# A change to a kernel

A Trainium2 kernel in Tile for eight cores. Each change is traced through the code before it is run; then its result is given, and at the end why.

## The inputs

From the reference program:

~~~python
D_MODEL = 2048
BATCH = 1
SEQ = 512
DEPTH = 1
GRID_W = 64
CTX_LEN = 256
N_MIXERS = 4
NORM_EPS = 1e-6
D_FF = 4 * D_MODEL
N_ADA = 6
FNO_GROUPS = 4
GMLP_CHUNK = 128
GMLP_HEADS = 16
GMLP_WIDTH = D_MODEL
DIFF_HEADS = 8
DIFF_HEAD_DIM = D_MODEL // DIFF_HEADS // 2
DIFF_BLOCK_Q = 128
ROPE_THETA = 10000.0
GLA_HEADS = 4
GLA_DK = D_MODEL // 2
GLA_DV = D_MODEL
GLA_DK_HEAD = GLA_DK // GLA_HEADS
GLA_DV_HEAD = GLA_DV // GLA_HEADS
GLA_GATE_RANK = 16
GLA_TAU = 16.0
GLA_CHUNK = 64
GLA_IN = 2 * GLA_DK + 2 * GLA_DV + 2 * GLA_GATE_RANK
kernel_name = 'hybrid_interleaved_fourier_gmlp_diffattn_gla_dit'
_drawn_inputs = setup_float32
def setup_float32(seed: int = 0) -> dict:
    key = jax.random.key(0)
    keys = iter(jax.random.split(key, 32))
    f32 = jnp.float32
    d = D_MODEL
    def nrm(shape, scale):
        return jax.random.normal(next(keys), shape, f32) * scale
    def gain(shape):
        return 1.0 + 0.05 * jax.random.normal(next(keys), shape, f32)
    n_a, n_b, n_c, n_d = (_layer_count(m) for m in range(N_MIXERS))
    return {
        'x': nrm((BATCH, SEQ, d), 1.0),
        'c': nrm((BATCH, d), 1.0),
        'ctx': nrm((BATCH, CTX_LEN, d), 1.0),
        'c_ctx': nrm((d,), 1.0),
        'w_ada': nrm((DEPTH, d, N_ADA * d), 0.5 * d ** -0.5),
        'b_ada': nrm((DEPTH, N_ADA * d), 0.02),
        'g_norm_mix': gain((DEPTH, d)),
        'g_norm_ffn': gain((DEPTH, d)),
        'w_ffn_in': nrm((DEPTH, d, D_FF), d ** -0.5),
        'w_ffn_out': nrm((DEPTH, D_FF, d), D_FF ** -0.5),
        'g_final': gain((d,)),
        'fno_w_out': nrm((n_a, d, d), d ** -0.5),
        'gmlp_w_in': nrm((n_b, d, 2 * GMLP_WIDTH), d ** -0.5),
        'gmlp_ln_g': gain((n_b, GMLP_WIDTH)),
        'gmlp_ln_b': nrm((n_b, GMLP_WIDTH), 0.02),
        'gmlp_w_s': nrm((n_b, GMLP_HEADS, GMLP_CHUNK, GMLP_CHUNK), GMLP_CHUNK ** -0.5),
        'gmlp_b_s': gain((n_b, GMLP_HEADS, GMLP_CHUNK)),
        'gmlp_w_out': nrm((n_b, GMLP_WIDTH, d), GMLP_WIDTH ** -0.5),
        'diff_w_in': nrm((n_c, d, 3 * d), d ** -0.5),
        'diff_lambda': nrm((n_c, 4, DIFF_HEAD_DIM), 0.1),
        'diff_subln_g': gain((n_c, 2 * DIFF_HEAD_DIM)),
        'diff_w_out': nrm((n_c, d, d), d ** -0.5),
        'gla_w_in': nrm((n_d, d, GLA_IN), d ** -0.5),
        'gla_w_gate_up': nrm((n_d, 2, GLA_GATE_RANK, GLA_DK), GLA_GATE_RANK ** -0.5),
        'gla_b_gate': nrm((n_d, 2, GLA_DK), 0.1),
        'gla_norm_g': gain((n_d, GLA_DV_HEAD)),
        'gla_w_out': nrm((n_d, GLA_DV, d), GLA_DV ** -0.5),
    }
def setup_float32(seed=0):
    import zlib
    import numpy as np
    out = dict(_drawn_inputs(seed))
    spreads = {}
    factors = {'g_norm_mix': 4.867, 'g_norm_ffn': 3.326}
    for name, (base, spread) in spreads.items():
        noise = np.random.default_rng([zlib.crc32(name.encode()), seed]).standard_normal(out[name].shape)
        drawn = base * np.exp(spread * noise) if base else spread * noise
        out[name] = jnp.asarray(drawn.astype(out[name].dtype))
    for name, factor in factors.items():
        out[name] = (out[name] * factor).astype(out[name].dtype)
    return out
def setup_inputs():
    return {k: jnp.asarray(v).astype(jnp.bfloat16) for k, v in setup_float32(0).items()}
~~~

## The kernel

This version passes the check below.

~~~python
import numpy as np
import ml_dtypes
import concourse.tile as tile
import concourse.bass as bass
from concourse import mybir
A8 = ("core_a", "core_b", "hbm")
BF = mybir.dt.bfloat16
F32 = mybir.dt.float32
ALU = mybir.AluOpType
ACTF = mybir.ActivationFunctionType
PSUM = bass.MemoryType.PSUM
N = 512
FW = 513
D = 2048
def input_shard_spec():
    return {
        "w_ffn_in": (None, None, A8),
        "w_ffn_out": (None, A8, None),
        "fno_w_out": (None, None, A8),
        "g_norm_mix": (None, A8),
        "g_norm_ffn": (None, A8),
        "g_final": (A8,),
    }
def _tables():
    s = 1.0 / np.sqrt(N)
    n = np.arange(N)[:, None].astype(np.float64)
    kc = np.arange(0, 257)[None, :]
    ks = np.arange(1, 257)[None, :]
    fn = np.concatenate([np.cos(2 * np.pi * ((n * kc) % N) / N), np.sin(2 * np.pi * ((n * ks) % N) / N)], axis=1) * s
    fn[:, 512] = 0.0
    fn = fn.reshape(4, 128, FW)[0:2].transpose(1, 0, 2).reshape(128, 2 * FW)
    wcol = np.ones((128, 1), np.float32)
    wcol[127] = 0.5
    return fn.astype(ml_dtypes.bfloat16), wcol
def kernel(tc, ins, outs):
    nc = tc.nc
    V, S, T, GP, SP = nc.vector, nc.scalar, nc.tensor, nc.gpsimd, nc.sync
    groups = [list(range(8))]
    fn_np, st_np = _tables()
    fn_d = nc.inline_tensor(fn_np, name="fn_tab")
    st_d = nc.inline_tensor(st_np, name="st_tab")
    pid = SP.partition_id()
    g512 = (pid // 2) * 512
    own = 256 * pid
    pidT = T.partition_id()
    hT = pidT % 2
    hV = V.partition_id() % 2
    hS = S.partition_id() % 2
    blkA = (pidT // 2) * 8 + 2 * (pidT % 2)
    blkB = (pidT // 2) * 8 + 2 * ((pidT + 1) % 2) + 4
    wada = ins["w_ada"][0].rearrange("(p j) (s c) -> p j s c", p=128, s=6)
    bada = ins["b_ada"][:, :].rearrange("o (s c) -> o s c", s=6)
    x2d = ins["x"][0]
    from contextlib import ExitStack
    with ExitStack() as st_:
        sb = st_.enter_context(tc.tile_pool(name="sb", bufs=1))
        ps = st_.enter_context(tc.tile_pool(name="ps", bufs=1, space=PSUM))
        hst = ExitStack()
        hd = hst.enter_context(tc.tile_pool(name="hd", bufs=1))
        def bank(i, shape, dt=F32, nm="acc"):
            return ps.tile(shape, dt, name=f"{nm}", tag=f"b{i}")
        wa1 = hd.tile([128, 16, 2, 256], BF, name="wa1")
        wga1 = hd.tile([128, 16, 256], BF, name="wga1")
        wsc2 = hd.tile([128, 16, 256], BF, name="wsc2")
        wf = hd.tile([128, 4, 4, 256], BF, name="wf")
        fn = hd.tile([128, 4, FW], BF, name="fn")
        stt = hd.tile([128, 1], F32, name="stt")
        xg = sb.tile([128, 4, N], BF, name="xg")
        gmix = hd.tile([1, 256], BF, name="gmix")
        gffn = hd.tile([1, 256], BF, name="gffn")
        c_sb = sb.tile([128, 16], BF, name="c_sb")
        em = sb.tile([128, 416], BF, name="em")
        brow = sb.tile([1, 6, 256], BF, name="brow")
        gfin = sb.tile([1, 256], BF, name="gfin")
        wsh2 = sb.tile([128, 16, 256], BF, name="wsh2", tag="w2")
        wi = sb.tile([128, 16, 1024], BF, name="wi")
        ident = em[:, 127:255]
        shiftm = em[:, 128:256]
        corner = em[:, 0:128]
        flip = em[:, 256:384]
        rsg = sb.tile([128, 8, 4], F32, name="rsg")
        adaC = sb.tile([128, 8, 4], BF, name="adaC")
        ag1A = sb.tile([128, 8, 257], BF, name="ag1A")
        ag1B = sb.tile([128, 8, 256], BF, name="ag1B")
        ag1e = sb.tile([8, 257], BF, name="ag1e")
        ssg = sb.tile([8, N], BF, name="ssg")
        h2g = [sb.tile([128, 8, N + 2], BF, name=f"h2g{j}") for j in range(2)]
        shg = sb.tile([128, 8, 2], BF, name="shg")
        rr = [sb.tile([128, 8, w], BF, name=f"rr{t}") for t, w in enumerate((256, 256, 256, 256))]
        yg = [sb.tile([128, 8, w], F32, name=f"yg{t}") for t, w in enumerate((129, 129, 129, 129))]
        shared = [rsg, adaC, ag1A, ag1B, ag1e, ssg, h2g[0], h2g[1], shg] + rr + yg
        with tc.collective(replica_groups=groups, shared_outs=[t[:] for t in shared], sems=22) as cc, \
                tc.manual_schedule():
            semi = iter(cc.sems)
            def after(d, i):
                tc.add_manual_dep(d.ins, i.ins.name, mybir.DependencyInfo(mybir.DependencyClass.Sync, mybir.DependencyReason.DATA), reason="order of loads")
            def bcast(out, in_, **kw):
                sem = next(semi)
                inc = cc.remote_dma_broadcast_einops(out, in_, remote_sem=sem, **kw)
                cc.wait_inc(sem, inc, acquire=[out])
            bulk = []
            def load(out, in_, gate=None, window=1 << 20):
                d = SP.dma_start(out=out, in_=in_)
                total = 0
                for prev, size in reversed(bulk):
                    total += size
                    if total >= window:
                        after(d, prev)
                        break
                if gate is not None:
                    after(d, gate)
                bulk.append((d, 2 * int(np.prod(out.shape))))
            wfv = ins["fno_w_out"][0].rearrange("(g t p) c -> p g t c", g=4, t=4)
            S.dma_start(out=c_sb[:], in_=ins["c"][0].rearrange("(p j) -> p j", p=128))
            S.dma_start(out=stt[:], in_=st_d[:, :])
            GP.dma_start(out=gmix[:], in_=ins["g_norm_mix"][:, :])
            GP.dma_start(out=gffn[:], in_=ins["g_norm_ffn"][:, :])
            GP.dma_start(out=gfin[:], in_=ins["g_final"][:].rearrange("(o c) -> o c", o=1))
            GP.dma_start(out=brow[:], in_=bada[:, :, bass.ds(256 * GP.partition_id(), 256)])
            load(fn[:, 0:2], fn_d[:, :].rearrange("p (t k) -> p t k", t=2))
            load(wf[:, 0], wfv[:, 0])
            load(wf[:, 1], wfv[:, 1])
            load(xg[:], x2d.rearrange("(t p) c -> p t c", p=128)[:, :, bass.ds(g512, N)])
            for g in range(2, 4):
                load(wf[:, g], wfv[:, g])
            for q in range(4):
                for s_i in range(2):
                    load(wa1[:, 4 * q:4 * q + 4, s_i], wada[:, 4 * q:4 * q + 4, s_i, bass.ds(own, 256)])
            def load_a2(w_t, s_i, q, n, **kw):
                load(w_t[:, 4 * q:4 * q + 4 * n], wada[:, 4 * q:4 * q + 4 * n, s_i, bass.ds(own, 256)], **kw)
            load_a2(wsc2, 4, 0, 2)
            load_a2(wsc2, 4, 2, 2)
            dmy = sb.tile([128, N], BF, name="dmy")
            V.memset(dmy[:], 0.0)
            epsc = sb.tile([128, 1], F32, name="epsc")
            GP.memset(epsc[:], 1e-6)
            sgn = hd.tile([128, FW], BF, name="sgn")
            V.memset(sgn[:], 1.0)
            V.memset(sgn[:, 1:FW:2], -1.0)
            for t in range(2):
                V.tensor_tensor(fn[:, 2 + t], fn[:, t], sgn[:], ALU.mult)
            ones128 = hd.tile([128, 128], BF, name="ones128")
            GP.memset(ones128[:], 1.0)
            GP.memset(em[:], 0.0)
            GP.affine_select(out=ident, in_=ones128[:], pattern=[[-1, 128]], compare_op=ALU.is_equal, fill=0.0, base=0, channel_multiplier=1)
            GP.affine_select(out=flip, in_=ones128[:], pattern=[[1, 128]], compare_op=ALU.is_equal, fill=0.0, base=-127, channel_multiplier=1)
            for g in range(4):
                GP.memset(em[:, 384 + 10 * g:385 + 10 * g], float(1 / np.sqrt(N)))
            one = sb.tile([1, 1], BF, name="one")
            GP.memset(one[:], 1.0)
            onesr = sb.tile([1, 128], BF, name="onesr")
            GP.memset(onesr[:], 1.0)
            onesc = sb.tile([128, 1], BF, name="onesc")
            GP.memset(onesc[:], 1.0)
            ones8 = sb.tile([8, 128], BF, name="ones8")
            GP.memset(ones8[:], 1.0)
            qs = [hd.tile([128, 257], F32, name=f"qs{j}") for j in range(2)]
            payB = hd.tile([128, 256], BF, name="payB")
            for j in range(2):
                GP.memset(qs[j][:, 256:257], 0.0)
            GP.memset(payB[:, 0:1], 0.0)
            def spin(i, n):
                pd = bank(i, [128, N], nm="pd")
                for _ in range(n):
                    T.matmul(pd[:], lhsT=dmy[:, 0:128], rhs=dmy[:], start=True, stop=True)
            spin(7, 10)
            sc = sb.tile([128, 16], BF, name="sc")
            S.activation(sc[:], c_sb[:], ACTF.Silu)
            warm = sb.tile([1, 1], F32, name="warm")
            S.activation(warm[:], epsc[0:1], ACTF.Sqrt)
            junk = hd.tile([128, 256], BF, name="junk")
            ssp = hd.tile([128, 4], F32, name="ssp")
            xoV = xg[:, :, bass.ds(256 * hV, 256)]
            junk2 = hd.tile([128, 256], BF, name="junk2")
            xoS = xg[:, :, bass.ds(256 * hS, 256)]
            for t in range(2):
                V.scalar_tensor_tensor(junk[:], xoV[:, t], 1.0, xoV[:, t], ALU.mult, ALU.mult, accum_out=ssp[:, t:t + 1])
                S.activation(junk2[:], xoS[:, 2 + t], ACTF.Square, accum_out=ssp[:, 2 + t:3 + t])
            bcast(rsg[:], ssp[:], repeat="R p f -> S p R f")
            wsum = hd.tile([128, 4, 2, 256], BF, name="wsum")
            def fold_rows(g):
                V.tensor_tensor(wsum[:, g:g + 2], wf[:, g:g + 2, 0:2], wf[:, g:g + 2, 2:4], ALU.add)
                V.tensor_tensor(wsum[:, g:g + 2, 0], wsum[:, g:g + 2, 0], wsum[:, g:g + 2, 1], ALU.add)
            gh = hd.tile([128, 2, 4, 2, 256], BF, name="gh")
            gi = [0]
            todo = []
            def fold_mm(pg, gp, hh, s_i, ts):
                base = 257 * s_i + (1 - s_i) + 128 * hh
                for t in ts:
                    T.matmul(pg[:], lhsT=fn[:, t, base:base + 128], rhs=wf[:, 2 * gp:2 * gp + 2, t], start=t == 0, stop=t == 3)
            def fold(gp, hh, parts=(0, 1), ts=range(4)):
                for s_i in parts:
                    pg = bank((0, 1, 2, 7)[gi[0] % 4], [128, 2, 256], nm="pg")
                    fold_mm(pg, gp, hh, s_i, ts)
                    todo.append((pg, gp, hh, s_i))
                    gi[0] += 1
                return pg
            def unload(n):
                for _ in range(n):
                    pg, gp, hh, s_i = todo.pop(0)
                    o = gh[:, hh, 2 * gp:2 * gp + 2, s_i]
                    if s_i == 0:
                        S.activation(o, pg[:], ACTF.Copy, scale=stt[:] if hh else 1.0)
                    else:
                        V.tensor_copy(o, pg[:])
            def ada_cols(out, w_t, s_i):
                for jt in range(2):
                    for jj in range(16):
                        T.matmul(out[:, jt:jt + 1], lhsT=w_t[:, jj, 128 * jt:128 * jt + 128], rhs=sc[:, jj:jj + 1], start=jj == 0, stop=False)
                    T.matmul(out[:, jt:jt + 1], lhsT=brow[:, s_i, 128 * jt:128 * jt + 128], rhs=one[:], start=False, stop=True)
            def row_cols(out, row):
                for jt in range(2):
                    T.matmul(out[:, jt:jt + 1], lhsT=row[:, 128 * jt:128 * jt + 128], rhs=one[:], start=True, stop=True)
            fold(0, 0)
            unload(2)
            fold(0, 1)
            rs = hd.tile([128, 4], F32, name="rs")
            V.tensor_reduce(rs[:], rsg[:].rearrange("p r f -> p f r"), mybir.AxisListType.X, ALU.add)
            S.activation(rs[:], rs[:], ACTF.Sqrt, scale=1.0 / D, bias=epsc[:])
            V.reciprocal(rs[:], rs[:])
            xAr = hd.tile([128, 4, 129], BF, name="xAr")
            xBr = hd.tile([128, 4, 128], BF, name="xBr")
            xAv = xg[:, :, bass.ds(128 * hV, 129)]
            xBv = xg[:, :, bass.ds(128 * ((hS + 1) % 2) + 256, 128)]
            for t in range(4):
                V.tensor_scalar(xAr[:, t], xAv[:, t], rs[:, t:t + 1], None, ALU.mult)
                S.activation(xBr[:, t], xBv[:, t, ::-1], ACTF.Copy, scale=rs[:, t:t + 1])
            unload(2)
            fold_rows(0)
            fold(1, 0)
            unload(1)
            pu = bank(4, [128, N], nm="pu")
            pv = bank(5, [128, N], nm="pv")
            pe = bank(6, [1, 257], nm="pe")
            for t in range(4):
                T.matmul(pu[:], lhsT=xAr[:, t, 1:129], rhs=fn[:, t, 0:N], start=t == 0, stop=t == 3)
            for t in range(4):
                T.matmul(pv[:], lhsT=xBr[:, t], rhs=fn[:, t, 0:N], start=t == 0, stop=t == 3)
            xoT = xg[:, :, bass.ds(256 * hT, 256)]
            pxt = bank(0, [128, 2, N], BF, nm="pxt")
            for jt in range(2):
                for t in range(4):
                    T.transpose(pxt[:, jt, 128 * t:128 * t + 128], xoT[:, t, 128 * jt:128 * jt + 128], ident)
            xT = hd.tile([128, 2, N], BF, name="xT")
            S.activation(xT[:], pxt[:], ACTF.Copy)
            unload(1)
            pada = bank(3, [128, 16], nm="pada")
            def ada1(q):
                for i in range(4):
                    s_i, jt = i // 2, i % 2
                    col = pada[:, 4 * q + i:4 * q + i + 1]
                    if q == 0:
                        T.matmul(col, lhsT=brow[:, s_i, 128 * jt:128 * jt + 128], rhs=one[:], start=True, stop=False)
                    for jj in range(4 * q, 4 * q + 4):
                        T.matmul(col, lhsT=wa1[:, jj, s_i, 128 * jt:128 * jt + 128], rhs=sc[:, jj:jj + 1], start=jj == 4 * q and q > 0, stop=jj == 4 * q + 3)
            spin(1, 1)
            pgm = bank(7, [128, 2], nm="pgm")
            row_cols(pgm, gmix)
            gmc = hd.tile([128, 2], F32, name="gmc")
            V.tensor_copy(gmc[:], pgm[:])
            for q in range(4):
                ada1(q)
            ads = hd.tile([128, 4], F32, name="ads")
            V.tensor_reduce(ads[:], pada[:, 0:16].rearrange("p (q i) -> p i q", q=4), mybir.AxisListType.X, ALU.add)
            colp = hd.tile([128, 2, 2], BF, name="colp")
            V.tensor_copy(colp[:, :, 0], ads[:, 0:2])
            cp = V.scalar_tensor_tensor(colp[:, :, 1], ads[:, 2:4], 1.0, gmc[:], ALU.add, ALU.mult)
            bcast(adaC[:], colp[:].rearrange("p j s -> p (j s)"), repeat="R p f -> S p R f")
            for t in range(4):
                T.matmul(pe[:], lhsT=xAr[:, t, 0:1], rhs=fn[:, t, 0:257], start=t == 0, stop=t == 3)
            fold(1, 1, (1,))
            spin(1, 1)
            fold_rows(2)
            load_a2(wga1, 2, 0, 2, gate=cp)
            load_a2(wga1, 2, 2, 1)
            aC = adaC[:].rearrange("p r f -> p (r f)")
            pcol = bank(3, [128, 6], nm="pcol")
            T.matmul(pcol[:, 0:2], lhsT=shiftm, rhs=aC[:, bass.ds(blkA, 2)], start=True, stop=False)
            T.matmul(pcol[:, 0:2], lhsT=corner, rhs=aC[:, bass.ds(blkA + 2, 2)], start=False, stop=True)
            T.matmul(pcol[:, 2:4], lhsT=flip, rhs=aC[:, bass.ds(blkB, 2)], start=True, stop=True)
            T.matmul(pcol[0:1, 4:6], lhsT=ident[:, 0:1], rhs=aC[:, bass.ds(blkA, 2)], start=True, stop=True)
            mc = hd.tile([128, 4], F32, name="mc")
            m0 = hd.tile([1, 2], F32, name="m0")
            V.tensor_copy(mc[:], pcol[:, 0:4])
            V.tensor_copy(m0[:], pcol[0:1, 4:6])
            mcn = hd.tile([128, 2], F32, name="mcn")
            V.tensor_scalar(mcn[:, 0:1], mc[:, 3:4], -1.0, None, ALU.mult)
            t1 = hd.tile([128, N], F32, name="t1")
            S.activation(t1[:, 257:N], pu[:, 257:N], ACTF.Copy, scale=mc[:, 1:2])
            S.activation(t1[:, 0:257], pu[:, 0:257], ACTF.Copy, scale=mc[:, 1:2])
            payA = hd.tile([128, 257], BF, name="payA")
            paye = hd.tile([1, 257], BF, name="paye")
            pb_ = V.scalar_tensor_tensor(payB[:, 1:256], pv[:, 257:N], mcn[:, 0:1], t1[:, 257:N], ALU.mult, ALU.add)
            bcast(ag1B[:], payB[:], repeat="R p f -> S p R f")
            V.tensor_tensor(mcn[:, 1:2], mc[:, 0:1], mc[:, 2:3], ALU.add)
            V.scalar_tensor_tensor(t1[:, 0:1], mcn[:, 1:2], float(np.sqrt(N)), t1[:, 0:1], ALU.mult, ALU.add)
            pl = V.scalar_tensor_tensor(payA[:], pv[:, 0:257], mc[:, 3:4], t1[:, 0:257], ALU.mult, ALU.add)
            load_a2(wga1, 2, 3, 1, gate=pl)
            bcast(ag1A[:], payA[:], repeat="R p f -> S p R f")
            V.tensor_scalar(m0[:, 0:1], m0[:, 0:1], float(np.sqrt(N)), None, ALU.mult)
            S.activation(paye[:], pe[:], ACTF.Copy, scale=m0[:, 1:2])
            S.activation(paye[:, 0:1], pe[:, 0:1], ACTF.Identity, scale=m0[:, 1:2], bias=m0[:, 0:1])
            bcast(ag1e[:], paye[:], repeat="R p f -> S (R p) f")
            fold(1, 1, (0,))
            unload(2)
            pg0 = bank(3, [8, 256], nm="pg0")
            for g in range(4):
                T.matmul(pg0[:], lhsT=em[:, 384 + 8 * g:392 + 8 * g], rhs=wsum[:, g, 0], start=g == 0, stop=g == 3)
            g0 = hd.tile([8, 256], BF, name="g0")
            V.tensor_copy(g0[:], pg0[:])
            pa = bank(1, [128, 4], nm="pa")
            row_cols(pa[:, 2:4], gffn)
            ada_cols(pa[:, 0:2], wsc2, 4)
            gfc = hd.tile([128, 2], F32, name="gfc")
            V.tensor_copy(gfc[:], pa[:, 2:4])
            m2 = sb.tile([128, 2], F32, name="m2")
            V.scalar_tensor_tensor(m2[:], pa[:, 0:2], 1.0, gfc[:], ALU.add, ALU.mult)
            xTm = hd.tile([128, 2, N], F32, name="xTm")
            for jt in range(2):
                S.activation(xTm[:, jt], xT[:, jt], ACTF.Copy, scale=m2[:, jt:jt + 1])
            pq = [bank(4 + j, [128, 256], nm="pq") for j in range(2)]
            pp = [bank(j, [128, 257], nm="pp") for j in range(2)]
            def q_mm(jt, lo, hi):
                for r in range(lo, hi):
                    T.matmul(pq[jt][:], lhsT=gh[:, r % 2, r // 2, 1, 128 * jt:128 * jt + 128], rhs=ag1B[:, r], start=r == 0, stop=r == 7)
            def p_mm(jt):
                for r in range(8):
                    T.matmul(pp[jt][:], lhsT=gh[:, r % 2, r // 2, 0, 128 * jt:128 * jt + 128], rhs=ag1A[:, r], start=r == 0, stop=False)
                T.matmul(pp[jt][:], lhsT=g0[:, 128 * jt:128 * jt + 128], rhs=ag1e[:], start=False, stop=True)
            pga = [bank(b, [128, 1], nm="pga") for b in (3, 7)]
            def ada2(lo, hi):
                for jt in range(2):
                    for jj in range(lo, hi):
                        T.matmul(pga[jt][:], lhsT=wga1[:, jj, 128 * jt:128 * jt + 128], rhs=sc[:, jj:jj + 1], start=False, stop=jj == 15)
            for jt in range(2):
                T.matmul(pga[jt][:], lhsT=brow[:, 2, 128 * jt:128 * jt + 128], rhs=one[:], start=True, stop=False)
            ada2(0, 12)
            spin(6, 2)
            q_mm(0, 0, 8)
            S.activation(qs[0][:, 0:256], pq[0][:], ACTF.Copy)
            q_mm(1, 0, 3)
            p_mm(0)
            ada2(12, 16)
            ac = sb.tile([128, 2], F32, name="ac")
            gm = sb.tile([128, 2], F32, name="gm")
            dr = hd.tile([128, 2, N], F32, name="dr")
            dx = sb.tile([128, 2, N], BF, name="dx")
            x1T = hd.tile([128, 2, N], BF, name="x1T")
            sq = hd.tile([128, 2, N], BF, name="sq")
            h2m = hd.tile([128, 2, N], BF, name="h2m")
            wiv = ins["w_ffn_in"][0].rearrange("(r j p) f -> p j r f", j=2, p=128)
            def load_wi(jt, cq, gate=None):
                load(wi[:, 8 * jt:8 * jt + 8, 256 * cq:256 * cq + 256], wiv[:, jt, :, 256 * cq:256 * cq + 256], gate=gate)
            load_wi(0, 0, gate=pl)
            def mix(jt, hf):
                if hf == 0:
                    return V.tensor_tensor(dr[:, jt, 0:257], pp[jt][:], qs[jt][:], ALU.subtract)
                return V.tensor_tensor(dr[:, jt, 511:256:-1], pp[jt][:, 1:256], qs[jt][:, 1:256], ALU.add)
            def mod(jt, lo, hi):
                return V.scalar_tensor_tensor(h2m[:, jt, lo:hi], dr[:, jt, lo:hi], gm[:, jt:jt + 1], xTm[:, jt, lo:hi], ALU.mult, ALU.add)
            mix(0, 0)
            V.tensor_tensor(gm[:, 0:1], pga[0][:], m2[:, 0:1], ALU.mult)
            mod(0, 0, 256)
            bcast(h2g[0][:, :, 0:256], h2m[:, 0, 0:256], repeat="R p f -> S p R f")
            mix(0, 1)
            hm0 = mod(0, 256, N)
            load_wi(0, 1, gate=hm0)
            bcast(h2g[0][:, :, 256:N], h2m[:, 0, 256:N], repeat="R p f -> S p R f")
            q_mm(1, 3, 8)
            S.activation(qs[1][:, 0:256], pq[1][:], ACTF.Copy)
            p_mm(1)
            V.tensor_tensor(gm[:, 1:2], pga[1][:], m2[:, 1:2], ALU.mult)
            for jt in range(2):
                V.tensor_copy(ac[:, jt:jt + 1], pga[jt][:])
            mix(1, 0)
            mix(1, 1)
            hm = mod(1, 0, N)
            bcast(h2g[1][:, :, 0:N], h2m[:, 1], repeat="R p f -> S p R f")
            load_wi(1, 0, gate=hm)
            for jt in range(2):
                S.activation(dx[:, jt], dr[:, jt], ACTF.Copy, scale=ac[:, jt:jt + 1])
                V.tensor_tensor(x1T[:, jt], dx[:, jt], xT[:, jt], ALU.add)
                S.activation(sq[:, jt], x1T[:, jt], ACTF.Square)
            for q in range(2):
                load(wsh2[:, 8 * q:8 * q + 8], wada[:, 8 * q:8 * q + 8, 3, bass.ds(own, 256)])
            load_wi(1, 1)
            for jt in range(2):
                for cq in range(2, 4):
                    load_wi(jt, cq)
            scf = sb.tile([128, 16], F32, name="scf")
            acc = sb.tile([128, 256], F32, name="acc")
            shb = sb.tile([128, 256], BF, name="shb")
            ga2b = sb.tile([128, 256], BF, name="ga2b")
            V.tensor_copy(scf[:], sc[:])
            def colsum(out, w_t, lo, hi, last):
                for j in range(lo, hi):
                    o = out if j == last else acc
                    if j == 0:
                        V.tensor_scalar(o[:], w_t[:, j], scf[:, j:j + 1], None, ALU.mult)
                    else:
                        V.scalar_tensor_tensor(o[:], w_t[:, j], scf[:, j:j + 1], acc[:], ALU.mult, ALU.add)
            def wi_t(j, r):
                return wi[:, 8 * j + r]
            pss = bank(6, [1, N], nm="pss")
            ssrow = sb.tile([1, N], BF, name="ssrow")
            hst.close()
            tl = st_.enter_context(tc.tile_pool(name="tl", bufs=1, reuse_waits="tile"))
            wk = st_.enter_context(tc.tile_pool(name="wk", bufs=2, reuse_waits="tile"))
            wo = tl.tile([128, 8, D], BF, name="wo")
            wov = ins["w_ffn_out"][0].rearrange("(k p) d -> p k d", p=128)
            aT = tl.tile([128, 8, N], BF, name="aT")
            bcol = sb.tile([128, 8], F32, name="bcol")
            rs2 = tl.tile([128, N], F32, name="rs2")
            tts = {}
            rls = {}
            def scale_z(f, zs):
                tts[f] = tl.tile([128, N], F32, name=f"tt{f % 5}", tag=f"tt{f % 5}")
                w = N // len(zs)
                for i, z in enumerate(zs):
                    V.tensor_tensor(tts[f][:, w * i:w * i + w], z[:, 0:w], rs2[:, w * i:w * i + w], ALU.mult)
            def act_a(f):
                rls[f] = wk.tile([128, N], F32, name="rl")
                S.activation(rls[f][:], tts[f][:], ACTF.Relu, bias=bcol[:, f:f + 1])
            def act_b(f):
                V.tensor_tensor(aT[:, f], rls[f][:], rls[f][:], ALU.mult)
            zb = {f: [bank(2 * f + i, [128, 256], nm="z") for i in range(2)] for f in range(2)}
            zb[2] = [bank(4, [128, N], nm="z")]
            zb[3] = [bank(5, [128, N], nm="z")]
            def z_mm(f, j, i=None):
                for ii in range(len(zb[f])) if i is None else (i,):
                    w = N // len(zb[f])
                    for r in range(8):
                        T.matmul(zb[f][ii][:], lhsT=wi_t(j, r)[:, 128 * f:128 * f + 128], rhs=h2g[j][:, r, w * ii:w * ii + w], start=j == 0 and r == 0, stop=j == 1 and r == 7)
            def bias(fs, b):
                pb = bank(b, [128, 8], nm="pb")
                for ff in fs:
                    for jj in range(2):
                        for r in range(8):
                            T.matmul(pb[:, ff:ff + 1], lhsT=wi_t(jj, r)[:, 128 * ff:128 * ff + 128], rhs=shg[:, r, jj:jj + 1],
                                     start=jj == 0 and r == 0, stop=jj == 1 and r == 7)
                V.tensor_copy(bcol[:, fs[0]:fs[-1] + 1], pb[:, fs[0]:fs[-1] + 1])
            for i in range(2):
                for f in range(2):
                    z_mm(f, 0, i)
            z_mm(2, 0)
            for jt in range(2):
                T.matmul(pss[:], lhsT=onesc[:], rhs=sq[:, jt], start=jt == 0, stop=jt == 1)
            V.tensor_copy(ssrow[:], pss[:])
            bcast(ssg[:], ssrow[:], repeat="R p f -> S (R p) f")
            colsum(shb, wsh2, 0, 6, 5)
            z_mm(3, 0)
            z_mm(0, 1)
            prs = bank(6, [128, N], nm="prs")
            T.matmul(prs[:], lhsT=ones8[:], rhs=ssg[:], start=True, stop=True)
            S.activation(rs2[:], prs[:], ACTF.Sqrt, scale=1.0 / D, bias=epsc[:])
            V.reciprocal(rs2[:], rs2[:])
            z_mm(1, 1)
            psh = bank(6, [128, 2], nm="psh")
            for jt in range(2):
                for jj in range(6, 16):
                    T.matmul(psh[:, jt:jt + 1], lhsT=wsh2[:, jj, 128 * jt:128 * jt + 128], rhs=sc[:, jj:jj + 1], start=jj == 6, stop=False)
                T.matmul(psh[:, jt:jt + 1], lhsT=brow[:, 3, 128 * jt:128 * jt + 128], rhs=one[:], start=False, stop=False)
                T.matmul(psh[:, jt:jt + 1], lhsT=shb[:, 128 * jt:128 * jt + 128], rhs=onesc[:], start=False, stop=True)
            shc = sb.tile([128, 2], BF, name="shc")
            S.activation(shc[:], psh[:], ACTF.Copy)
            bcast(shg[:], shc[:], repeat="R p f -> S p R f")
            for j in range(2):
                V.tensor_copy(h2g[j][:, :, N:N + 1], shg[:, :, j:j + 1])
            wga2 = sb.tile([128, 16, 256], BF, name="wga2", tag="w2")
            for q in range(2):
                load(wga2[:, 8 * q:8 * q + 8], wada[:, 8 * q:8 * q + 8, 5, bass.ds(own, 256)])
            for k in range(8):
                load(wo[:, k], wov[:, k])
            for f in range(2, 4):
                z_mm(f, 1)
            for f in range(4):
                scale_z(f, zb[f])
            colsum(ga2b, wga2, 0, 8, 15)
            for f in range(4, 8):
                b0, b1 = {4: (6, 7), 5: (1, 2), 6: (3, 4), 7: (5, 6)}[f]
                za, zc = bank(b0, [128, 256], nm="z"), bank(b1, [128, 257], nm="z")
                for j in range(2):
                    for r in range(8):
                        w = wi_t(j, r)[:, 128 * f:128 * f + 128]
                        fl = dict(start=j == 0 and r == 0, stop=j == 1 and r == 7)
                        T.matmul(za[:], lhsT=w, rhs=h2g[j][:, r, 0:256], **fl)
                        T.matmul(zc[:], lhsT=w, rhs=h2g[j][:, r, 256:513], **fl)
                if f == 4:
                    bias(range(0, 4), 0)
                    for ff in range(4):
                        act_a(ff)
                        if ff:
                            act_b(ff - 1)
                scale_z(f, [za, zc])
                V.tensor_copy(bcol[:, f:f + 1], zc[:, 256:257])
                act_a(f)
                act_b(f - 1)
                if f < 6:
                    colsum(ga2b, wga2, (8, 12)[f - 4], (12, 16)[f - 4], 15)
            act_b(7)
            onesq = tl.tile([128, 128], BF, name="onesq")
            V.memset(onesq[:], 1.0)
            gr = tl.tile([128, 2, 256], F32, name="gr")
            x1k = tl.tile([128, 4, 256], F32, name="x1k")
            def late_b():
                pgr = bank(6, [128, 2, 256], nm="pgr")
                T.matmul(pgr[:, 0], lhsT=onesq[:], rhs=ga2b[:], start=True, stop=False)
                T.matmul(pgr[:, 0], lhsT=onesr[:], rhs=brow[:, 5], start=False, stop=True)
                T.matmul(pgr[:, 1], lhsT=onesr[:], rhs=gfin[:], start=True, stop=True)
                S.activation(gr[:], pgr[:], ACTF.Copy)
            def late_c(ts):
                for t in ts:
                    px = bank(6 + t % 2, [128, 256], BF, nm="px")
                    for jt in range(2):
                        T.transpose(px[:, 128 * jt:128 * jt + 128], dx[:, jt, 128 * t:128 * t + 128], ident)
                    V.tensor_tensor(x1k[:, t], px[:], xoV[:, t], ALU.add)
            def ffn_out(t, mid, mid_k={}):
                if -1 in mid:
                    mid[-1]()
                sd = wk.tile([128, D], BF, name="sd")
                pos = [bank((4 * t + n) % 6, [128, N], nm="po") for n in range(4)]
                def mm(n, k):
                    T.matmul(pos[n][:], lhsT=aT[:, k, 128 * t:128 * t + 128], rhs=wo[:, k, N * n:N * n + N], start=k == 0, stop=k == 7)
                if t == 0:
                    for k in range(6):
                        for n in range(4):
                            mm(n, k)
                        if k in mid_k:
                            mid_k[k]()
                for n in range(4):
                    for k in range(6 if t == 0 else 0, 8):
                        mm(n, k)
                    if n % 2:
                        S.activation(sd[:, N * n:N * n + N], pos[n][:], ACTF.Copy)
                    else:
                        V.tensor_copy(sd[:, N * n:N * n + N], pos[n][:])
                    if n in mid:
                        mid[n]()
                bcast(rr[t][:], sd[:].rearrange("p (s f) -> p s f", s=8), rearrange="R p S f -> S p R f")
            def finish(t):
                xx = wk.tile([128, 256], F32, name="xx")
                s4 = wk.tile([128, 4, 256], F32, name="s4")
                V.tensor_tensor(s4[:], rr[t][:, 0:4], rr[t][:, 4:8], ALU.add)
                V.tensor_tensor(s4[:, 0:2], s4[:, 0:2], s4[:, 2:4], ALU.add)
                V.tensor_tensor(s4[:, 0], s4[:, 0], s4[:, 1], ALU.add)
                V.tensor_tensor(xx[:], s4[:, 0], gr[:, 0], ALU.mult)
                V.tensor_tensor(xx[:], xx[:], x1k[:, t], ALU.add)
                y = wk.tile([128, 129], F32, name="y")
                jk = wk.tile([128, 256], BF, name="jk")
                S.activation(jk[:], xx[:], ACTF.Square, accum_out=y[:, 128:129])
                V.tensor_tensor(y[:, 0:128].bitcast(BF), xx[:], gr[:, 1], ALU.mult)
                bcast(yg[t][:], y[:], repeat="R p f -> S p R f")
            def last_out():
                sd = wk.tile([128, D], BF, name="sd")
                xx = wk.tile([128, 256], F32, name="xx")
                jk = wk.tile([128, 256], BF, name="jk")
                y = wk.tile([128, 129], F32, name="y")
                sp = wk.tile([128, 3], F32, name="sp")
                parts = ((0, 128), (128, 192), (192, 256))
                sds = [sd[:, 8 * lo:8 * hi].rearrange("p (s f) -> p s f", s=8) for lo, hi in parts]
                prs = {}
                def group(n, b, lo, hi):
                    po = bank(b, [128, hi - lo, 64], nm="po")
                    for k in range(8):
                        T.matmul(po[:], lhsT=aT[:, k, 384:512], rhs=wo[:, k].rearrange("p (s n i) -> p n s i", s=8, n=4)[:, n, lo:hi], start=k == 0, stop=k == 7)
                    return po
                def send(i):
                    lo, hi = parts[i]
                    bcast(rr[3][:, :, lo:hi], sds[i], rearrange="R p S f -> S p R f")
                def reduce(i):
                    lo, hi = parts[i]
                    prs[i] = bank((6, 7, 5)[i], [128, hi - lo], nm="pr")
                    for r in range(8):
                        T.matmul(prs[i][:], lhsT=ident, rhs=rr[3][:, r, lo:hi], start=r == 0, stop=r == 7)
                def residual(i):
                    lo, hi = parts[i]
                    V.tensor_tensor(xx[:, lo:hi], prs[i][:], gr[:, 0, lo:hi], ALU.mult)
                    V.tensor_tensor(xx[:, lo:hi], xx[:, lo:hi], x1k[:, 3, lo:hi], ALU.add)
                    S.activation(jk[:, lo:hi], xx[:, lo:hi], ACTF.Square, accum_out=sp[:, i:i + 1])
                    V.tensor_tensor(y[:, lo // 2:hi // 2].bitcast(BF), xx[:, lo:hi], gr[:, 1, lo:hi], ALU.mult)
                    if i == 2:
                        return V.tensor_reduce(y[:, 128:129], sp[:], mybir.AxisListType.X, ALU.add)
                def gather(i):
                    lo, hi = parts[i][0] // 2, parts[i][1] // 2 + (i == 2)
                    bcast(yg[3][:, :, lo:hi], y[:, lo:hi], repeat="R p f -> S p R f")
                po = group(0, 0, 0, 8)
                V.tensor_copy(sds[0][:, :, 0:64], po[:])
                po = group(1, 1, 0, 8)
                S.activation(sds[0][:, :, 64:128], po[:], ACTF.Copy)
                send(0)
                finish(2)
                po = group(2, 2, 0, 8)
                S.activation(sds[1], po[:], ACTF.Copy)
                send(1)
                reduce(0)
                residual(0)
                po = group(3, 3, 0, 4)
                V.tensor_copy(sds[2][:, 0:4], po[:])
                po = group(3, 4, 4, 8)
                S.activation(sds[2][:, 4:8], po[:], ACTF.Copy)
                send(2)
                gather(0)
                o2 = store(2)
                reduce(1)
                residual(1)
                gather(1)
                reduce(2)
                after(o2, residual(2))
                gather(2)
            def store(t):
                st = wk.tile([128, 2], F32, name="st")
                V.tensor_reduce(st[:, 0:1], yg[t][:, :, 128:129], mybir.AxisListType.XY, ALU.add)
                S.activation(st[:, 1:2], st[:, 0:1], ACTF.Sqrt, scale=1.0 / D, bias=epsc[:])
                V.reciprocal(st[:, 0:1], st[:, 1:2])
                ot = wk.tile([128, 8, 256], BF, name="ot")
                if t == 3:
                    V.tensor_scalar(ot[:, 0:4], yg[t][:, 0:4, 0:128].bitcast(BF), st[:, 0:1], None, ALU.mult)
                    SP.dma_start(out=outs[0][0, 128 * t:128 * t + 128, 0:1024], in_=ot[:, 0:4].rearrange("p r f -> p (r f)"))
                    V.tensor_scalar(ot[:, 4:6], yg[t][:, 4:6, 0:128].bitcast(BF), st[:, 0:1], None, ALU.mult)
                    S.activation(ot[:, 6:8], yg[t][:, 6:8, 0:128].bitcast(BF), ACTF.Copy, scale=st[:, 0:1])
                    return S.dma_start(out=outs[0][0, 128 * t:128 * t + 128, 1024:D], in_=ot[:, 4:8].rearrange("p r f -> p (r f)"))
                V.tensor_scalar(ot[:, 0:6], yg[t][:, 0:6, 0:128].bitcast(BF), st[:, 0:1], None, ALU.mult)
                S.activation(ot[:, 6:8], yg[t][:, 6:8, 0:128].bitcast(BF), ACTF.Copy, scale=st[:, 0:1])
                return SP.dma_start(out=outs[0][0, 128 * t:128 * t + 128, :], in_=ot[:].rearrange("p r f -> p (r f)"))
            ffn_out(0, {3: lambda: late_c([2, 3])}, {3: late_b, 5: lambda: late_c([0, 1])})
            ffn_out(1, {1: lambda: finish(0)})
            ffn_out(2, {-1: lambda: store(0), 0: lambda: finish(1)})
            store(1)
            last_out()
            store(3)
~~~

## The check

Each version is built for the chip and then run in the instruction-level simulator with its race detector on. The run must end, and the outputs must be finite and agree with the reference within bounds. A version can fail by a data race, a semaphore race, a deadlock, NaN or inf, wrong values, a read of memory that it has not written, or a refusal by the build. The simulator fills memory that was never written with NaN and refuses most reads of bytes that still belong to an earlier tile. Tile gives a tile its slot at its first write; tiles of one tag take their slots in the order in which the code first writes them, while other ready work may be reordered; a deadlock over slots is found when the kernel is built. The race detector takes semaphore waits and drains, with what follows from them, as order. Queue order serves between TensorE's matmuls and transposes, except in the row-tile case below; on another engine it does not order a compute instruction's write after an earlier compute instruction's read, whatever the distance. It also counts as data races, when nothing orders them, two engines on one PSUM bank and 32-partition quadrant, reads included; two matmuls from different row tiles of one tiling mode into one bank and quadrant; and two Pool instructions in which different Q7 cores both read or both write the same 16 partitions, the cores being counted from each operand's start partition. A wait on an engine's compute instruction covers its earlier compute instructions. Most reads of SBUF or PSUM bytes last written under another tensor's name are refused, padding included.

## Change 1, to the kernel above

~~~diff
--- before.py
+++ after.py
@@ -308,6 +308,7 @@
                 T.matmul(pg0[:], lhsT=em[:, 384 + 8 * g:392 + 8 * g], rhs=wsum[:, g, 0], start=g == 0, stop=g == 3)
             g0 = hd.tile([8, 256], BF, name="g0")
             V.tensor_copy(g0[:], pg0[:])
+            spin(6, 2)
             pa = bank(1, [128, 4], nm="pa")
             row_cols(pa[:, 2:4], gffn)
             ada_cols(pa[:, 0:2], wsc2, 4)
@@ -335,10 +336,8 @@
             for jt in range(2):
                 T.matmul(pga[jt][:], lhsT=brow[:, 2, 128 * jt:128 * jt + 128], rhs=one[:], start=True, stop=False)
             ada2(0, 12)
-            spin(6, 2)
             q_mm(0, 0, 8)
             S.activation(qs[0][:, 0:256], pq[0][:], ACTF.Copy)
-            q_mm(1, 0, 3)
             p_mm(0)
             ada2(12, 16)
             ac = sb.tile([128, 2], F32, name="ac")
@@ -366,7 +365,7 @@
             hm0 = mod(0, 256, N)
             load_wi(0, 1, gate=hm0)
             bcast(h2g[0][:, :, 256:N], h2m[:, 0, 256:N], repeat="R p f -> S p R f")
-            q_mm(1, 3, 8)
+            q_mm(1, 0, 8)
             S.activation(qs[1][:, 0:256], pq[1][:], ACTF.Copy)
             p_mm(1)
             V.tensor_tensor(gm[:, 1:2], pga[1][:], m2[:, 1:2], ALU.mult)
@@ -414,7 +413,7 @@
             tts = {}
             rls = {}
             def scale_z(f, zs):
-                tts[f] = tl.tile([128, N], F32, name=f"tt{f % 5}", tag=f"tt{f % 5}")
+                tts[f] = tl.tile([128, N], F32, name=f"tt{f % 4}", tag=f"tt{f % 4}")
                 w = N // len(zs)
                 for i, z in enumerate(zs):
                     V.tensor_tensor(tts[f][:, w * i:w * i + w], z[:, 0:w], rs2[:, w * i:w * i + w], ALU.mult)
@@ -431,14 +430,6 @@
                     w = N // len(zb[f])
                     for r in range(8):
                         T.matmul(zb[f][ii][:], lhsT=wi_t(j, r)[:, 128 * f:128 * f + 128], rhs=h2g[j][:, r, w * ii:w * ii + w], start=j == 0 and r == 0, stop=j == 1 and r == 7)
-            def bias(fs, b):
-                pb = bank(b, [128, 8], nm="pb")
-                for ff in fs:
-                    for jj in range(2):
-                        for r in range(8):
-                            T.matmul(pb[:, ff:ff + 1], lhsT=wi_t(jj, r)[:, 128 * ff:128 * ff + 128], rhs=shg[:, r, jj:jj + 1],
-                                     start=jj == 0 and r == 0, stop=jj == 1 and r == 7)
-                V.tensor_copy(bcol[:, fs[0]:fs[-1] + 1], pb[:, fs[0]:fs[-1] + 1])
             for i in range(2):
                 for f in range(2):
                     z_mm(f, 0, i)
@@ -475,7 +466,24 @@
                 z_mm(f, 1)
             for f in range(4):
                 scale_z(f, zb[f])
-            colsum(ga2b, wga2, 0, 8, 15)
+            tmp = [sb.tile([128, 256], F32, name=f"tmp{i}") for i in range(2)]
+            gacc = acc
+            for j in range(16):
+                d = gacc if j == 0 else tmp[j % 2]
+                GP.tensor_scalar(d[:], wga2[:, j], scf[:, j:j + 1], None, ALU.mult)
+                if j:
+                    GP.tensor_tensor((ga2b if j == 15 else gacc)[:], gacc[:], d[:], ALU.add)
+            shf = sb.tile([128, 8, 2], F32, name="shf")
+            V.tensor_copy(shf[:], shg[:])
+            bacc = tl.tile([128, N], F32, name="bacc")
+            bb = tl.tile([128, N], BF, name="bb")
+            for i in range(16):
+                j, r = i // 8, i % 8
+                o = bb if i == 15 else bacc
+                if i == 0:
+                    V.tensor_scalar(o[:], wi_t(j, r)[:, 0:N], shf[:, r, j:j + 1], None, ALU.mult)
+                else:
+                    V.scalar_tensor_tensor(o[:], wi_t(j, r)[:, 0:N], shf[:, r, j:j + 1], bacc[:], ALU.mult, ALU.add)
             for f in range(4, 8):
                 b0, b1 = {4: (6, 7), 5: (1, 2), 6: (3, 4), 7: (5, 6)}[f]
                 za, zc = bank(b0, [128, 256], nm="z"), bank(b1, [128, 257], nm="z")
@@ -486,7 +494,10 @@
                         T.matmul(za[:], lhsT=w, rhs=h2g[j][:, r, 0:256], **fl)
                         T.matmul(zc[:], lhsT=w, rhs=h2g[j][:, r, 256:513], **fl)
                 if f == 4:
-                    bias(range(0, 4), 0)
+                    pb = bank(0, [128, 4], nm="pb")
+                    for ff in range(4):
+                        T.matmul(pb[:, ff:ff + 1], lhsT=bb[:, 128 * ff:128 * ff + 128], rhs=onesc[:], start=True, stop=True)
+                    V.tensor_copy(bcol[:, 0:4], pb[:])
                     for ff in range(4):
                         act_a(ff)
                         if ff:
@@ -495,8 +506,6 @@
                 V.tensor_copy(bcol[:, f:f + 1], zc[:, 256:257])
                 act_a(f)
                 act_b(f - 1)
-                if f < 6:
-                    colsum(ga2b, wga2, (8, 12)[f - 4], (12, 16)[f - 4], 15)
             act_b(7)
             onesq = tl.tile([128, 128], BF, name="onesq")
             V.memset(onesq[:], 1.0)
~~~

### Trace

1. The hunks, in order.
 - `spin(6, 2)` moves up to just after the `g0` copy: PSUM tag b6, TensorE only.
 - The old spin and `q_mm(1, 0, 3)` go, and `q_mm(1, 3, 8)` becomes `q_mm(1, 0, 8)`: `pq[1]`, bank 5.
 - The `tt` tags go from five to four: pool `tl`.
 - The helper `bias` goes: PSUM b0, `shg`, `wi`.
 - The VectorE `colsum(ga2b, wga2, ...)` calls go. GP gets a 16-trip loop over `tmp0`, `tmp1`, `acc`, `ga2b`. VectorE gets `shf`, `bacc` and `bb`.
 - `pb` becomes `[128, 4]` in b0, filled by four matmuls from `bb`.

2. Moved spin. Does bank 6 still hold something live? Its previous tile is `pe`, whose last readers are the two `S.activation(paye...)` lines, and both stand before the new spin. The next b6 tile is `pss`, written by TensorE after `pd`. The spin's operand `dmy` was memset early. The `pd` tile waits for its slot on ScalarE work that reads only `pe` and `m0`, both produced earlier, so no cycle forms.

3. Moved `q_mm`. For `jt=1` the loop now runs r=0 with start, r=1 to 6, and r=7 with stop, without a break. All of it precedes the `qs[1]` activation. `pq[1]` gets its b5 slot later, and b5's previous tile `pv` was read long before by the `payB` and `payA` lines. The next b5 tile is `zb[3]`, which follows. `pp[0]` in b0 and `pga` in b3 and b7 are other banks, so the Trainium skill's clearing of bits per bank and quadrant reaches no open group. The values are those of the split call.

4. Four `tt` tags. `tts[4]` now takes `tt0`, whose old tile is `tts[0]`. Can its first write block forever? In trip f=4 the code runs `act_a(0)` to `act_a(3)` before `scale_z(4)`. `act_a(0)` needs `bcol[:, 0:4]`, copied by VectorE earlier in the same trip. `act_a(2)` needs an `rl` slot out of two, freed by `act_b(0)`, which VectorE issues right after `act_a(1)`. So all of `tt0` to `tt3` are read before `scale_z(4)` to `scale_z(7)` write them. f=7 takes `tt3`, read by `act_a(3)`. The slot waits all point backwards in code.

5. GP loop. j=0: `d` is `acc`, written by `GP.tensor_scalar`. j=1: `tmp1` is written, then `acc = acc + tmp1`. j=2: `tmp0`. j=14: `tmp0`. j=15: `tmp1`, with the sum going to `ga2b` in bf16. All 16 products enter once, so `ga2b` is the same column partial as before.
 - Operands are SBUF only, start at partition 0, and use an fp32 `[128,1]` scalar. GP touches no PSUM. Both Pool instructions split the partitions the same way, so each Q7 core stays on its own 16.
 - Is `acc` still in use by VectorE? Its last VectorE reader is the j=5 step of `colsum(shb, wsh2, 0, 6, 5)`, earlier in code. Tile sees that read, and GP's first write waits for it.
 - Is the rewrite of `tmp1` at j=3 ordered after the j=1 add read it? The j=2 add reads the `acc` that the j=1 add wrote, so it carries a wait on that add. It stands in the GP queue before the j=3 scale. That wait closes it, and likewise at j=15.
 - `wga2` has its DMA waits. Its slot is that of `wsh2`, whose readers are the early colsum and the `psh` matmuls, all earlier. `scf` is written by VectorE before.

6. `late_b` reads `ga2b` on TensorE, now after GP instead of VectorE. If broadcasts are issued from the GP queue, later ones come behind these 31 instructions. None of the 31 waits for a later broadcast or a later TensorE result, so this costs time but makes no loop.

7. Bias. `shf` copies the whole `shg` `[128,8,2]`, whose arrival is acquired by `wait_inc`; another VectorE copy already reads it nearby. The first trip i=0 writes `bacc` from `wi_t(0,0)[:, 0:512]` times `shf[:,0,0]`. i=8 uses `wi_t(1,0)` and `shf[:,0,1]`. i=15 writes `bb` from `wi_t(1,7)`, `shf[:,7,1]` and `bacc`. That is the old sum over `jj` and `r`, leaving the partition sum to the matmul with `onesc`. One bf16 rounding of partials is new; it is a fraction of a percent of each partial and averages over 128 partitions.
 - `wi` columns 0 to 511 come from the cq=0 and cq=1 loads for both jt, and are tracked. `bacc` and `bb` are written in full before reading. They take bytes freed by `hd`, whose last readers, such as `sq` in the `pss` matmul, come earlier in code.

8. `pb` in b0: the prior tile `zb[0][0]` is read by `scale_z(0)`. Four matmuls each have start and stop on one column. Each clears bits only, not the data of columns already finished. The copy reads all four columns. The next b0 tile, `pos`, waits for that copy.

9. Space, per partition, in 32-byte units. `sb` was 115904; `tmp` adds 2048 and `shf` 64, giving 118016. `tl`: `wo` 32768, `aT` 8192, `rs2` 2048, `tt` 8192, `bacc` 2048, `bb` 1024, `onesq` 256, `gr` 2048, `x1k` 4096, giving 60672. `wk`: rl 2048, sd 4096, xx 1024, s4 4096, y 544, jk 512, st 32, ot 4096, sp 32, sum 16480, doubled 32960. Total 211648. The Trainium skill gives about 208 KiB usable, which is 212992 bytes, so 1344 remain. In the head phase `hd` is about 85800, and with `sb` the total is about 203800. It fits, narrowly; the exact builder limit is not printed.

10. Weighing. No accumulation, slot, bank or ordering fault followed from the steps. The riskiest new access is GP's rewrite of `tmp` and its takeover of `acc`, closed by the add's read of `acc` written by the previous add and by Tile's wait on the earlier colsum. The residual risk is the narrow space margin, then GP operand rules. The forecast is a pass.

Verdict before the run: it passes the check (chance of passing: 83 in 100).

### Result

The version passed the check.

## Why change 1 passed

A near version was refused by the build:

~~~text
ValueError: Not enough space for pool "wk" with 32.1875 kb per partition, max_allocated=0 in MemoryType.SB. There was 30.34375 kb per partition left
Pool allocated at kernel.py:459
~~~

From that version to this one:

~~~diff
--- before.py
+++ after.py
@@ -414,5 +414,5 @@
             rls = {}
             def scale_z(f, zs):
-                tts[f] = tl.tile([128, N], F32, name=f"tt{f % 5}", tag=f"tt{f % 5}")
+                tts[f] = tl.tile([128, N], F32, name=f"tt{f % 4}", tag=f"tt{f % 4}")
                 w = N // len(zs)
                 for i, z in enumerate(zs):
@@ -468,5 +468,5 @@
                 scale_z(f, zb[f])
             tmp = [sb.tile([128, 256], F32, name=f"tmp{i}") for i in range(2)]
-            gacc = sb.tile([128, 256], F32, name="gacc")
+            gacc = acc
             for j in range(16):
                 d = gacc if j == 0 else tmp[j % 2]
~~~

The easiest break was space. The near version's message gives `wk` 32.1875 kb, or 32960 bytes, and 30.34375 kb, or 31072 bytes, left: 1888 short.

Two lines differ. `tag=f"tt{f % 4}"` drops one `[128, N]` F32 slot, 2048 bytes per partition. `gacc = acc` drops a `[128, 256]` F32 tile, 1024 bytes. The first alone exceeds the shortfall. Together they give back 3072, leaving 1184 bytes if `gacc` was in the refused total (likely; the message gives no list).

Both savings reuse storage. With four tags `tts[4]` takes the slot of `tts[0]`. In trip f=4, `act_a(0)` to `act_a(3)` stand before `scale_z(f, [za, zc])`, so every old tile has its reader first and no slot wait points forward.

`acc` was last read by VectorE in `colsum(shb, wsh2, 0, 6, 5)`, earlier in the code, so Tile makes GP's first write wait. From j=2 on, each GP add reads the `acc` that the add before it wrote. That wait also covers the earlier read of `tmp` before its rewrite two trips later.

The deciding rule, that pools must fit a partition, comes from the message. The slot order comes from the code.

The trace in hindsight. Step 9 decided it, with steps 4 and 5 clearing the reuse. Its pool sums recount: `sb` 118016, `tl` 60672, `wk` 32960, the last exactly the message's 32.1875 kb.

Step 9 is false in "so 1344 remain": the near message's 31072 bytes plus 3072 freed, less 32960, gives 1184, counting `gacc` as in the refused total. The 160 bytes between are not explained by printed lines.

Step 7's "They take bytes freed by `hd`" guesses a placement. Step 6 left the queue of the broadcasts open. The result settles the fit, the slot order and the bf16 `bb` for the simulator; a chip run is not run.

To carry over. When a change adds tiles to a nearly full partition and pays for them by sharing tags or reusing a buffer, add up the pools in bytes and check that each shared slot's last reader stands before its next writer.
